# A change to a kernel

A Trainium2 kernel in Tile. Each change is traced through the code before it is run; then its result is given, and at the end why.

## The inputs

From the reference program:

~~~python
D_MODEL = 1024
BATCH = 1
SEQ = 512
DEPTH = 1
N_META = 16
EPS = 1e-6
ATT_HEADS = 8
ATT_HEAD_DIM = 64
ATT_WIDTH = ATT_HEADS * ATT_HEAD_DIM
Q_BLOCK = 128
HGRN_HEADS = 8
HGRN_K = 128
HGRN_V = 128
HGRN_KEY_WIDTH = HGRN_HEADS * HGRN_K
HGRN_WIDTH = HGRN_HEADS * HGRN_V
HGRN_CHUNK = 64
N_GROUPS = 4
EXPERTS_PER_GROUP = 8
N_EXPERTS = N_GROUPS * EXPERTS_PER_GROUP
TOP_K = 2
EXPERT_FF = 512
MOE_BLOCK = 128
IN_SIZES = (ATT_WIDTH, ATT_WIDTH, ATT_WIDTH, ATT_HEADS, HGRN_KEY_WIDTH, HGRN_KEY_WIDTH, HGRN_WIDTH, HGRN_WIDTH, D_MODEL, D_MODEL)
IN_WIDTH = sum(IN_SIZES)
D_FF = 2816
FOURIER_GROUPS = 8
FOURIER_GROUP_DIM = 64
D_FOURIER = FOURIER_GROUPS * FOURIER_GROUP_DIM
D_SCONV = 512
SCONV_WIDTH = 3
DN_HEADS = 4
DN_HEAD_DIM = 128
D_DN = DN_HEADS * DN_HEAD_DIM
DN_CONV_WIDTH = 3
CHUNK = 64
N_BRANCH = 3
PROJ_SIZES = (D_FOURIER, 3 * D_SCONV, 3 * D_DN, D_DN, 2 * DN_HEADS, 2 * DN_HEADS, N_BRANCH * D_MODEL)
_drawn_inputs = setup_inputs
def setup_inputs(seed=0):
    out = dict(first_inputs(seed))
    for name, value in second_inputs(seed + 1).items():
        if name != "x":
            out[name + "_2"] = value
    return out
def setup_inputs(seed=0):
    import zlib
    import numpy as np
    out = dict(_drawn_inputs(seed))
    spreads = {}
    factors = {'hgrn_norm_w': 3.416, 'b_router_group': 6.093, 'b_router_expert': 4.662, 'dn_norm_2': 3.91}
    for name, (base, spread) in spreads.items():
        noise = np.random.default_rng([zlib.crc32(name.encode()), seed]).standard_normal(out[name].shape)
        drawn = base * np.exp(spread * noise) if base else spread * noise
        out[name] = jnp.asarray(drawn.astype(out[name].dtype))
    for name, factor in factors.items():
        out[name] = (out[name] * factor).astype(out[name].dtype)
    return out
~~~

## The kernel

This version passes the check below. Parts that the changes do not touch are left out, as marked.

~~~python
import numpy as np
from contextlib import ExitStack
from itertools import chain
import concourse.bass as bass
import concourse.tile as tile
from concourse import mybir
F32 = mybir.dt.float32
F32R = mybir.dt.float32r
I32 = mybir.dt.int32
U8 = mybir.dt.uint8
BF = mybir.dt.bfloat16
AF = mybir.ActivationFunctionType
OP = mybir.AluOpType
AX = mybir.AxisListType
PSUM = bass.MemoryType.PSUM
P = 128
D = 1024
KT = D // P
NM = 16
S = 512
NT = S // P
T = NM + S
HT = T // 2
EPS = 1e-6
LN_EXP_SET = 6
HEADS = 8
NE = 32
ROWS = 64
OVER = 8
CAP = ROWS
# ... lines 31 to 36 stand in the diff
    VC[_name] = (_n, _w)
    _n += _w
VC_N = _n
VR = {}
_n = 0
for _name, _w in (("br", 36), ("alog", 8), ("dtb", 8), ("nffn", 1024), ("nfinal", 1024), ("g0", 1024)):
    VR[_name] = (_n, _w)
    _n += _w
VR_N = VR["nffn"][0]
def fourier_tables():
    n = np.arange(HT)[None, :]
    tok = np.zeros((P, 2, 5, HT))
    for r in range(2):
        t = 2 * np.arange(HT)[:, None] + r
        a = 2.0 * np.pi * ((t * n) % T) / T
        for j, f in enumerate((np.cos(a), -np.sin(a))):
# ... lines 53 to 58 left out
    for j, f in enumerate((np.cos(a), np.sin(a))):
# ... lines 60 to 62 left out
def shape_constants():
# ... lines 64 to 66 left out
    f = {
        "ident": (p == c),
# ... lines 69 to 72 left out
    fm = {
        "iota": np.broadcast_to(np.arange(256)[None, :], (P, 256)),
        "iotam": np.broadcast_to(np.arange(NE)[None, :] - 64, (P, NE)),
        "g256": np.broadcast_to(4096 - 256 * np.arange(8)[None, :], (P, 8)),
        "slotid": p + 128 * np.arange(NE // 2)[None, :] - 4096,
# ... lines 78 to 87 left out
    for d in (f, fm, fd):
        off, cols, n = {}, [], 0
        for k, v in d.items():
            v = np.asarray(v, np.float32)
            off[k] = (n, v.shape[1])
            cols.append(v)
            n += v.shape[1]
        arrays.append(np.ascontiguousarray(np.concatenate(cols, 1)))
        offs.append(off)
    return arrays, offs
class Builder:
    def __init__(self, nc, tc, io, es, dbg=None):
        self.nc, self.tc, self.io, self.es, self.dbg = nc, tc, io, es, dbg or {}
        self.uid = 0
        self.last_act = None
    def pool(self, name, bufs, es=None, **kw):
        if kw.get("space") is not bass.MemoryType.DRAM:
            kw.setdefault("reuse_waits", "tile")
        return (es or self.es).enter_context(self.tc.tile_pool(name=name, bufs=bufs, **kw))
    def nm(self, s):
        self.uid += 1
        return f"{s}_{self.uid}"
    def t(self, pool, shape, dt=F32, tag=None, name=None):
        n = name or tag
        return pool.tile(list(shape), dt, tag=tag or name, name=self.nm(n))
# ... lines 113 to 119 left out
        self.C = {}
# ... lines 121 to 147 left out
    def constants(self, pool, j):
        src = self.io[f"consts{j}"]
# ... lines 150 to 160 left out
    def pg(self):
        return self.ptile("g", [P, 2, 512])
    def px(self):
        return self.ptile("x", [P, 2, 512])
    def p1(self):
        return self.ptile("s", [P, 512])
# ... lines 167 to 179 left out
    def after(self, i, j):
        self.tc.add_manual_dep(
            i.ins, j.ins.name, mybir.DependencyInfo(mybir.DependencyClass.NoSync, mybir.DependencyReason.DATA), reason="table")
# ... lines 183 to 190 left out
    def slab(self, src, r0, kt, c0, ncol, pool=None, share=False):
# ... lines 192 to 195 left out
        raw = v(wp.tile([P, self.WF], F32, tag="raw", name=self.nm("raw"), bufs=2 if pool else self.raws))
        hi = v(self.t(wp, (P, self.WF), F32R, tag="whi"))
        lo = v(self.t(wp, (P, self.WF), F32R, tag="wlo"))
# ... lines 199 to 210 left out
    def run(steps):
        for _ in steps:
            pass
    def mm3_steps(self, outs, w, kt, c0, m, x, slices, step=2):
        nc = self.nc
        wh, wl = w
# ... lines 217 to 226 left out
    def split(self, hi, lo, src):
        self.nc.scalar.copy(hi, src)
        self.nc.vector.tensor_tensor(lo, src, hi.bitcast(F32), OP.subtract)
    def gemm(self, src, r0, kt, c0, ncols, x, full, evac, slabw=256, big=False):
# ... lines 231 to 236 left out
    def slabs(self, src, r0, kt, c0, ncols):
        wd = min(ncols, self.WF // kt // P * P)
        nxt = self.slab(src, r0, kt, c0, wd)
        for s0 in range(0, ncols, wd):
            w = nxt
            for m in range(0, wd, P):
                if m + P == wd and s0 + wd < ncols:
                    nxt = self.slab(src, r0, kt, c0 + s0 + wd, wd)
                yield w, m, (s0 + m) // P
# ... lines 246 to 262 left out
        nc, tc, io = self.nc, self.tc, self.io
# ... lines 264 to 317 left out
    def interleave(a, b, ratio):
        end = object()
# ... lines 320 to 326 left out
    def mixers(self, es, oes, tiles):
        nc, io, u = self.nc, self.io, self.u
# ... lines 329 to 346 left out
        self.filled, self.hg, self.at, self.late = set(), {}, {}, None
# ... lines 348 to 350 left out
        some = lambda n: [self.gate_item(*g) for _, g in zip(range(n), gates)]
# ... lines 352 to 371 left out
        end = object()
        cores = [hgrn(), att()]
        acc = 0.0
        while cores:
            for c in list(cores):
                if next(c, end) is end:
                    cores.remove(c)
                    if len(cores) == 1:
                        assert self.pairs == 4
                        aes.close()
                        xp = self.gh = self.pool("b1a", 1, oes)
# ... lines 383 to 391 left out
    def filler(self, items):
# ... lines 393 to 398 left out
        nxt = load()
        while nxt:
            f, key, w = nxt
            nxt = load()
            yield from f(w)
            self.filled.add(key)
            nxt = nxt or load()
# ... lines 406 to 408 left out
    def gate_item(self, n, m):
        nc = self.nc
        def ev(p):
# ... lines 412 to 419 left out
            def end():
# ... lines 421 to 425 left out
    def flush(self, after=None):
        end, self.late = self.late, None
# ... lines 428 to 435 left out
        def tile(shape, tag, full, ev):
            def f(w):
                x = self.t(self.aw, shape, tag=tag)
                st.append(x)
                return self.tile_steps(w, KT, 0, self.u, full, lambda p: ev(x, p), not full)
            return f
# ... lines 442 to 463 left out
    def att_setup(self, ap_, es):
        nc, io, C, V = self.nc, self.io, self.C, self.V
# ... lines 466 to 469 left out
        with ExitStack() as e2:
# ... lines 471 to 491 left out
            pr, pm = self.p1(), self.p1()
            nc.tensor.transpose(pm[:8, :NM], ct[:NM, 0], C["ident"][:NM, :NM])
            for i in range(NT):
                nc.tensor.transpose(pr[:8, i * P : (i + 1) * P], ct[:, 1 + i], C["ident"])
# ... lines 496 to 523 left out
    def to_token_major(self, pool, p, dst, j):
# ... lines 525 to 527 left out
        pt, pm = self.p1(), self.p1()
        for i in range(NT):
            nc.tensor.transpose(pt[:, i * P : (i + 1) * P], vf[:, NM + i * P : NM + (i + 1) * P], self.C["ident"])
        nc.tensor.transpose(pm[:NM, :P], vf[:, :NM], self.C["ident"])
# ... lines 532 to 534 left out
        nc, C, cd, ct = self.nc, self.C, self.cd, self.ct
# ... lines 536 to 569 left out
                    nc.tensor.transpose(tp[:, b * P : (b + 1) * P], lg[:, NM + b * P : NM + (b + 1) * P], C["ident"])
                tm = tp[:, 384:] if i < 3 else self.p1()[:, :P]
                nc.tensor.transpose(tm[:NM], lg[:, :NM], C["ident"])
# ... lines 573 to 606 left out
    def hgrn_pair(self, wk, j0, q, vt):
        nc, C, V = self.nc, self.C, self.V
# ... lines 609 to 623 left out
        def small(kx, qx, k0, level):
            pp = self.p1()
            pv = pview(pp, 64)
# ... lines 627 to 640 left out
        while w <= 256:
# ... lines 642 to 659 left out
            elif w == 64:
                pp = self.p1()
                pv = pview(pp, w)
# ... lines 663 to 667 left out
            elif w == 128:
# ... lines 669 to 672 left out
                nc.scalar.copy(sc1, pp[:, :].rearrange("p (m b t) -> p m b t", m=2, b=2))
            else:
                for m in (0, 1):
# ... lines 676 to 678 left out
                    nc.scalar.copy(sc2[:, m], pp[:, :].rearrange("p (b t) -> p b t", b=2))
            yield
            if w == 32:
                for r in (0, 64):
                    nc.scalar.copy(scd[r : r + 64, :, :, r : r + 64], scc[r : r + 64])
            for lo, n in (((0, T),) if w <= 8 else ((NM, S),)):
                pL, pR = halves(pre, lo, n, w)
                sL, sR = halves(suf, lo, n, w)
# ... lines 687 to 691 left out
        qk = wk.tile([P, 2, S], F32, tag="qk", name=self.nm("qk"), bufs=2)
        km = self.t(wk, (P, 2, NM), tag="km")
        e = wk.tile([P, 2, S], F32, tag="e", name=self.nm("e"), bufs=2)
# ... lines 695 to 698 left out
        for m in (0, 1):
# ... lines 700 to 702 left out
            nc.scalar.copy(scm, pp[:NM, :])
            po = self.p1()
            vs = slice(m * P, (m + 1) * P)
# ... lines 706 to 711 left out
            e = wk.tile([P, 2, S], F32, tag="e", name=self.nm("e"), bufs=2)
# ... lines 713 to 720 left out
    def block1_out(self, es):
        nc, io = self.nc, self.io
        fm = lambda d: d.rearrange("(k p) t -> p k t", p=P)
        self.dump("o_a", self.oa, fm)
        wk = self.pool("b1ow", 2, es)
        for w, c, m in self.slabs(io["w_hgrn_out"], 0, KT, 0, D):
            ga = self.t(wk, (P, S), tag="g0")
            nc.sync.dma_start(ga, self.gd[1, m * P : (m + 1) * P])
            gb = self.t(wk, (P, S), tag="g2")
            nc.sync.dma_start(gb, self.gd[2, m * P : (m + 1) * P])
            def ev(p):
                nc.vector.tensor_tensor(gb, gb, p, OP.mult)
                nc.vector.tensor_tensor(ga, ga, gb, OP.add)
                self.split(self.mx[0][:, m], self.mx[1][:, m], ga)
            if m == KT - 1:
# ... lines 736 to 750 stand in the diff
        nc, io, h2 = self.nc, self.io, self.h2
        mh, ml = self.mx
        nc.sync.dma_start(h2, io["x"].rearrange("(i p) d -> p i d", p=P))
# ... lines 754 to 760 stand in the diff
                    for c in range(2):
                        nc.tensor.matmul(acc[i][c], xx[:, k, t], ww[:, c * 512 : (c + 1) * 512],
                                         start=k == 0 and n == 0, stop=k == KT - 1 and n == 2)
            if k == 0:
                yield
        for i in range(NT):
            if i < 2:
                nc.vector.tensor_tensor(self.two(h2[:, i]), self.two(h2[:, i]), big[i], OP.add)
            else:
                for c in range(2):
                    x = h2[:, i, c * 512 : (c + 1) * 512]
                    nc.vector.tensor_tensor(x, x, acc[i][c], OP.add)
        self.dump("h2", h2, lambda d: d.rearrange("(i p) d -> p i d", p=P))
    def pow_rstd(self, dst, ss, scale=1.0 / D):
# ... lines 775 to 777 left out
    def first_of(self, eq, idx, t, x, mx, n):
        nc = self.nc
        b3 = lambda a: a.unsqueeze(2).to_broadcast([P, NT, n])
        iota = lambda k: self.C[k][:, :n].unsqueeze(1).to_broadcast([P, NT, n])
        nc.vector.tensor_tensor(eq, x, b3(mx), OP.is_equal)
        nc.vector.scalar_tensor_tensor(t, eq, -64.0, iota("iota"), OP.mult, OP.add)
        nc.vector.tensor_reduce(idx, t, AX.X, OP.min)
        nc.vector.tensor_tensor(eq, iota("iotam"), b3(idx), OP.is_equal)
    def route(self, rp):
        nc, io, C, V = self.nc, self.io, self.C, self.V
# ... lines 788 to 790 left out
        eb = ExitStack()
        bp = self.pool("routeb", 1, eb, side="right")
        nf = self.t(bp, (P, D), name="nffn")
        nc.sync.dma_start(nf, io["vrow"][:, VR_N : VR_N + D])
# ... lines 795 to 797 left out
        trib = self.t(bp, (P, P), BF, name="tribf")
        nc.vector.tensor_copy(trib, C["tri"][:, 7 : 7 + P])
        oneb = self.t(rp, (P, P), BF, name="onebf")
# ... lines 801 to 805 left out
        for i in range(NT):
            pt = self.pg()
            for k in range(KT):
                nc.tensor.transpose(pt[:, k // 4, (k % 4) * P : (k % 4 + 1) * P], h2[:, i, k * P : (k + 1) * P], C["ident"])
            vT = bp.tile([P, 2, 512], F32, tag="vT", name=self.nm("vT"), bufs=2)
            nc.scalar.copy(vT[:, 0], pt[:, 0])
            nc.vector.tensor_copy(vT[:, 1], pt[:, 1])
# ... lines 813 to 815 left out
            sq = bp.tile([P, D], F32, tag="sq", name=self.nm("sq"), bufs=1)
            nc.scalar.activation(sq, h2[:, i], AF.Square, accum_out=ss[:, i : i + 1])
# ... lines 818 to 820 left out
        for i in range(NT):
            v = bp.tile([P, D], F32, tag="v", name=self.nm("v"), bufs=2)
            if i < 2:
                stt(v, h2[:, i], rs[:, i : i + 1], nf, OP.mult, OP.mult)
            else:
                nc.scalar.mul(v, h2[:, i], rs[:, i : i + 1])
# ... lines 827 to 838 left out
        ts(gt, goh, 1.0, 3.0e38, OP.subtract, OP.mult)
        x = self.t(bp, (P, NT, NE), name="x")
# ... lines 841 to 843 left out
        E = self.t(bp, (P, 2, NT, NE), name="E")
        et = self.t(bp, (P, NT, NE), name="et")
# ... lines 846 to 848 left out
        self.first_of(E[:, 0], idx[:, 0], et, x, m[:, 0], NE)
        stt(x, E[:, 0], -3.0e38, x, OP.mult, OP.add)
        red(m[:, 1], x, AX.X, OP.max)
        self.first_of(E[:, 1], idx[:, 1], et, x, m[:, 1], NE)
        M = self.t(rp, (P, NT, NE), BF, name="M")
# ... lines 854 to 856 left out
        for j in range(1, NT):
            nc.tensor.matmul(pp[:, j * NE : P], oneb, M[:, : NT - j].rearrange("p i e -> p (i e)"), start=False, stop=j == NT - 1)
# ... lines 859 to 869 left out
        last = tt(keyg, key0.rearrange("p a b -> p (a b)").unsqueeze(1).to_broadcast([P, 8, 2 * NT]),
           C["g256"].unsqueeze(2).to_broadcast([P, 8, 2 * NT]), OP.add)
        self.key, self.place, self.keyg = key, place, keyg
        eb.close()
        yield
        ge = self.t(rp, (P, NT, 4), name="ge")
        self.after(tt(ge, g, b3(gm, 4), OP.subtract), last)
# ... lines 877 to 880 left out
        ex = self.t(rp, s4, name="ex")
        self.after(tt(ex, m[:, 1], m[:, 0], OP.subtract), last)
# ... lines 883 to 890 left out
        rows = []
        for n, src in enumerate((key0, gates)):
            r = self.t(kp, (P, 2, S), name=f"row{n}")
            for a in range(2):
                pr = self.p1()
                for i in range(NT):
                    nc.tensor.matmul(pr[:, i * P : (i + 1) * P], src[:, a, i : i + 1].to_broadcast([P, P]), C["ident"], start=True, stop=True)
                nc.scalar.copy(r[:, a], pr[:, :])
            rows.append(r)
        self.rows = rows
        pm = self.p1()
        for i in range(NT):
            nc.tensor.matmul(pm[:, :NE], oneb, M[:, i], start=i == 0, stop=i == NT - 1)
        cnt = self.t(rp, (P, 1), name="cnt")
# ... lines 905 to 939 stand in the diff
        more = [x[:, c] for x in (self.pg(), self.pg()) for c in range(2)] if last else []
        for n in range(2 * NT):
            i, c = n % NT, n // NT
# ... lines 943 to 1082 stand in the diff
        y = y[:ROWS].rearrange("p (c d) -> p c d", c=2)
        rd, kk, kr, kb = (b[:, 896 + 8 * n : 904 + 8 * n].rearrange("p (a i) -> p a i", a=2) for n in range(4))
        rr, base = b[:, 928:929], b[:, 929:930]
        with tc.If(count > CAP):
            ts(rd, self.place, float(CAP), None, OP.is_ge)
            for k in range(2, -(-S // CAP)):
                stt(rd, self.place, float(k * CAP), rd, OP.is_ge, OP.add)
            stt(kk, rd, -float(CAP), self.key, OP.mult, OP.add)
            ts(kk, kk, 4096.0, None, OP.add)
            nc.vector.memset(rr, 0.0)
            with tc.For_i(CAP, count, CAP):
                ts(rr, rr, 1.0, None, OP.add)
                ts(kr, rd, rr, None, OP.is_equal)
                stt(kr, kk, 131072.0, kr, OP.add, OP.mult)
                ts(kr, kr, -131072.0, None, OP.add)
                nc.vector.memset(base, 0.0)
                with tc.For_i(0, NE, 1) as e:
                    ts(kb, kr, base, None, OP.subtract)
                    ts(base, base, float(ROWS), None, OP.add)
                    for i in range(NT):
                        io_ = C["iota"][:, :ROWS]
                        ka, kc = (kb[:, n, i : i + 1] for n in range(2))
                        ga, gb = (self.gates[:, n, i : i + 1] for n in range(2))
                        ts(og[:, i], io_, ka, None, OP.is_equal)
                        ts(ow[:, i], og[:, i], ga, None, OP.mult)
                        ts(t, io_, kc, None, OP.is_equal)
                        tt(og[:, i], og[:, i], t, OP.add)
                        stt(ow[:, i], t, gb, ow[:, i], OP.mult, OP.add)
                    for k in range(KT):
                        pt = self.p1()
                        for i in range(NT):
                            for hl in range(2):
                                nc.tensor.matmul(pt[:, :ROWS], self.v[hl][:, i, k * P : (k + 1) * P].bitcast(F32), og[:, i], start=i == 0 and hl == 0, stop=i == NT - 1 and hl == 1)
                        nc.vector.tensor_copy(xT[:, k], pt[:, :ROWS])
                    ph = self.pg()
                    for k in range(KT):
                        nc.sync.dma_start(w, io["w_expert_in"][bass.ds(e, 1), k * P : (k + 1) * P, :].rearrange("o p d -> p (o d)"))
                        for c in range(2):
                            nc.tensor.matmul(ph[:ROWS, c, :], xT[:, k], w[:, c * 512 : (c + 1) * 512], start=k == 0, stop=k == KT - 1)
                    nc.scalar.activation(hu, ph[:ROWS, 0], AF.Silu)
                    tt(hu, hu, ph[:ROWS, 1], OP.mult)
                    pt = self.p1()
                    for k in range(4):
                        nc.tensor.transpose(pt[:, k * ROWS : (k + 1) * ROWS], hu[:, k * P : (k + 1) * P], C["ident"][:ROWS, :ROWS])
                    nc.vector.tensor_copy(hT, pt[:, : 4 * ROWS].rearrange("p (k s) -> p k s", k=4))
                    py = self.pg()
                    for k in range(4):
                        nc.sync.dma_start(w, io["w_expert_out"][bass.ds(e, 1), k * P : (k + 1) * P, :].rearrange("o p d -> p (o d)"))
                        for c in range(2):
                            nc.tensor.matmul(py[:ROWS, c, :], hT[:, k], w[:, c * 512 : (c + 1) * 512], start=k == 0, stop=k == 3)
                    nc.vector.tensor_copy(y, py[:ROWS])
                    pt = self.p1()
                    for i in range(NT):
                        nc.tensor.transpose(pt[:ROWS, i * P : (i + 1) * P], ow[:, i], C["ident"])
                    nc.vector.tensor_copy(oT, pt[:ROWS])
                    for i in range(NT):
                        pa = self.pg()
# ... lines 1140 to 1142 left out
    def enter(self, xt, tp, rs, split):
        nc, h2 = self.nc, self.h2
        ss = self.t(tp, (P, 2, NT), name="css")
        for j in range(0, NT, 2):
            col = lambda a, n, i: a[:, n, i : i + 1]
            sq = lambda x, n, i: nc.scalar.activation(tp.tile([P, D], BF, tag="sq", name=self.nm("sq"), bufs=1), x, AF.Square, accum_out=col(ss, n, i))
            for i in range(j, j + 2):
                q = sq(h2[:, i], 0, i)
                if i == 0:
                    for x in split[0][0]:
                        self.after(q, x)
            for i in range(j, j + 2):
                m = nc.vector.tensor_tensor(xt[:, i], h2[:, i], self.nrow[:, 0], OP.mult)
                if j:
                    self.after(m, last)
                a = self.t(tp, (P, 1), tag="ca")
                nc.vector.tensor_scalar(a, col(ss, 0, i), EPS / D, EPS * EPS, OP.mult, OP.add)
                q = sq(xt[:, i], 1, i)
                nc.vector.tensor_scalar(col(rs, 1, i), col(ss, 1, i), 1.0 / D, a, OP.mult, OP.add)
                r = nc.gpsimd.tensor_tensor(col(rs, 1, i), col(rs, 1, i), self.mhalf[:, :1], OP.pow)
            for i in range(j, j + 2):
                last = nc.vector.scalar_tensor_tensor(h2[:, i], xt[:, i], col(rs, 1, i), self.nrow[:, 1], OP.mult, OP.mult)
            if j == 0:
                for x in split[1][0]:
                    self.after(x, q)
                yield
            for x in split[1][1][j // 2 : j // 2 + 1]:
                self.after(x, r)
        self.pow_rstd(rs[:, 0], ss[:, 0])
    def meta2(self):
        nc = self.nc
        x = self.t(self.cp, (P, KT, NM), name="meta2x")
        es = ExitStack()
# ... lines 1176 to 1187 left out
        es.close()
    def to_features(self, src, i, put):
        pt = self.pg()
        for k in range(KT):
            self.nc.tensor.transpose(pt[:, k // 4, (k % 4) * P : (k % 4 + 1) * P], src[:, k * P : (k + 1) * P], self.C["ident"])
        for a in range(2):
            put(4 * a, pt[:, a].rearrange("p (k t) -> p k t", k=4))
    def enter_steps(self, h, x, xt, rs):
        nc = self.nc
        c = lambda i: slice(NM + i * P, NM + (i + 1) * P)
        for i in range(NT):
            self.to_features(self.h2[:, i], i, lambda k, p: self.split(x[0][:, k : k + 4, c(i)], x[1][:, k : k + 4, c(i)], p))
            if i:
                yield
        for i in range(NT):
            nc.scalar.mul(xt[:, i], xt[:, i], rs[:, 0, i : i + 1])
            self.to_features(xt[:, i], i, lambda k, p: nc.scalar.copy(h[:, k : k + 4, c(i)], p))
            yield
    def vrow(self, name):
        a, w = VR[name]
        return self.vr[:, a : a + w]
    def block1_all(self, h2es):
        nc = self.nc
        with ExitStack() as e2:
            wo = self.proj_residual(self.block1(e2, h2es))
            next(wo)
            self.wes.close()
# ... lines 1215 to 1229 stand in the diff
                    rp = self.pool("route", 1, e4, side="right")
                    routing = self.route(rp)
                    next(routing)
                    with ExitStack() as e5:
                        self.experts(e5, early, routing)
                we.close()
                self.nrow = self.t(self.pool("nrow", 1, h2es, side="right"), (P, 2, D), name="nrow")
                nc.sync.dma_start(self.nrow, self.io["vrow"][:, VR_N + D :].rearrange("p (a d) -> p a d", a=2))
                self.ses = ExitStack()
                self.stream(self.ses, 2048, 2, "right")
                for tag in ("wlo", "whi", "raw"):
                    self.wp.tile([P, self.WF], F32, tag=tag, name=self.nm(tag), bufs=2)
                self.ffn_first(self.io["ffn1_wi_2"])
    def block2(self):
        nc, V, io = self.nc, self.V, self.io
# ... lines 1245 to 1247 left out
        with ExitStack() as es:
            self.hd = self.t(self.pool("b2d", 1, es, space=bass.MemoryType.DRAM), (D, S), name="hd")
            xp = self.pool("b2x", 1, es)
            x = (self.t(xp, (P, KT, T), F32R, name="x2h"), self.t(xp, (P, KT, T), F32R, name="x2l"))
            self.u2 = x
            fes, res = ExitStack(), ExitStack()
            hes, ses = ExitStack(), self.ses
# ... lines 1255 to 1257 left out
            xt = acc.rearrange("p k t -> p (k t)")[:, : NT * D].rearrange("p (i d) -> p i d", i=NT)
            with ExitStack() as e2:
# ... lines 1260 to 1262 left out
                next(enter)
                nc.sync.dma_start(h[:, :, :NM], io["m2T"].rearrange("(k p) t -> p k t", p=P))
                self.split(x[0][:, :, :NM], x[1][:, :, :NM], self.meta)
                pre = self.enter_steps(h, x, xt, rs)
                next(pre)
                self.run(enter)
# ... lines 1269 to 1271 left out
            first = []
            uf = lambda j: lambda: first.append(self.slab(io["w_in_2"], 0, KT, 256 * j, 256, share=True))
            spill = lambda half, a, b: nc.sync.dma_start(fm(self.hd)[:, :, max(a - NM, 0) : b - NM], h[:, :, max(a, NM) : b])
            ch = [self.norm_chain(h, acc, T, j, gh[:, 8:16], g(2), x, spill) for j in range(2)]
            step = lambda c: lambda: next(c, None)
            self.weave(gemm, [(3, step(ch[0])), (9, uf(0)), (14, step(ch[0])), (15, uf(1))])
            fes.close()
            def leave():
                self.dump("hb1", h, fm)
                res.close()
                hes.close()
                ses.close()
                self.release_h2()
                self.h = self.merged = self.t(self.pool("b2r", 1, es, side="right"), (P, KT, S), name="hres")
            gemm, acc = self.mixer2(res, ses, ch[1], first, leave)
            xp = self.pool("b2z", 1, es)
            x3 = (self.t(xp, (P, KT, S), F32R, name="x3h"), self.t(xp, (P, KT, S), F32R, name="x3l"))
            h = self.h
            ch = [self.norm_chain(h, acc, S, j, g(3), g(4), x3, None) for j in range(2)]
            self.first = []
            fw = lambda c: lambda: self.first.append(self.slab(io["ffn2_wi_2"], 0, KT, c, 256, share=True))
# ... lines 1293 to 1322 left out
        for _ in steps:
# ... lines 1324 to 1326 left out
        for _, f in calls:
# ... lines 1328 to 1390 left out
        self.first, parts = [], []
# ... lines 1392 to 1395 left out
    def ffn(self, es, n, x, H, acc, wi, wo, pre):
        nc = self.nc
        tp = self.pool("fft", 2, es)
        def finish(i, sa, su, view, half):
            a, b = self.cols(n, half)[0][0], self.cols(n, half)[-1][1]
            nc.vector.tensor_tensor(view(sa), view(sa), su, OP.mult)
            self.split(H[0][:, i, a:b], H[1][:, i, a:b], sa[:, a:b])
        def unit(i, w, half=None, ahead=None):
            if half is None:
                for m in (0, 1):
                    sa = self.t(tp, (P, n), tag="sa")
                    def ev(p, view):
                        self.last_fn = nc.scalar.activation(view(sa), p, AF.Silu)
                    yield from self.prod(w[1], KT, m * P, x, n, half, ev)
                    if m and ahead:
                        ahead()
                    yield from self.prod(w[0], KT, m * P, x, n, half, lambda p, view: finish(i + m, sa, p, view, half))
            else:
                su = [self.t(tp, (P, n), tag="su") for _ in range(2)]
                for m in (0, 1):
                    yield from self.prod(w[0], KT, m * P, x, n, half, lambda p, view: nc.scalar.copy(view(su[m]), p))
                for m in (0, 1):
                    sa = self.t(tp, (P, n), tag="sa")
                    def ev(p, view):
                        nc.scalar.activation(view(sa), p, AF.Silu)
                        finish(i + m, sa, view(su[m]), view, half)
                    yield from self.prod(w[1], KT, m * P, x, n, half, ev)
# ... lines 1423 to 1428 left out
        for part, nf in enumerate(parts):
            end = part == len(parts) - 1
            gate = None
            for s0 in range(0, nf, 2):
                c0 = (f0 + s0) * P
                nxt = []
# ... lines 1435 to 1442 left out
            def tile(w, k, half=None):
                def ev(p, view):
                    a = acc[:, k]
                    if part == 0:
                        nc.scalar.copy(view(a), p)
                    else:
                        nc.vector.tensor_tensor(view(a), view(a), p, OP.add)
                    if end:
                        self.square_sum(a, n, k, half)
                return self.prod(w, nf, k % 2 * P, H, n, half, ev)
            ws = []
            nxt = gate
            for k in range(0, KT, 2):
# ... lines 1456 to 1460 left out
                if k + 2 < KT:
                    nxt = self.slab(wo, f0 * P, nf, (k + 2) * P, 256)
# ... lines 1463 to 1471 left out
    def mixer2(self, res, ses, pre, first, leave):
        nc, io = self.nc, self.io
        fm = lambda d: d.rearrange("(k p) t -> p k t", p=P)
        m = [a[:, :, :S] for a in self.u2]
        with ExitStack() as es:
# ... lines 1477 to 1486 left out
            def tile(w, k, half=None):
                def ev(p, view):
                    nc.scalar.copy(view(acc[:, k]), p)
                    self.square_sum(acc[:, k], S, k, half)
                return self.prod(w, KT, k % 2 * P, m, S, half, ev)
            ws = []
# ... lines 1493 to 1507 left out
        nc, io = self.nc, self.io
# ... lines 1509 to 1523 left out
        nc, io = self.nc, self.io
# ... lines 1525 to 1541 left out
    def fourier(self, pre, first, leave):
        nc, io, C = self.nc, self.io, self.C
        with ExitStack() as es:
            uf = self.t(self.pool("fou", 1, es), (P, 4, 2, HT), name="uf")
            def tile(j, half):
                (a, b), = self.cols(T, half)
                def ev(p, view):
                    nc.scalar.copy(uf[:, j, :, a // 2 : b // 2].rearrange("p r t -> p t r"), p.rearrange("p (t r) -> p t r", r=2))
                return self.prod(first[j // 2], KT, j % 2 * P, self.u2, T, half, ev)
# ... lines 1551 to 1558 left out
            xp = self.pool("fo", 1, es)
# ... lines 1560 to 1598 left out
            last = None
            for j in range(4):
# ... lines 1601 to 1604 left out
                last = a
# ... lines 1606 to 1613 left out
    def sconv(self):
        nc, io, V = self.nc, self.io, self.V
        two = self.two
        with ExitStack() as es:
            xp = self.pool("sc", 1, es)
# ... lines 1619 to 1642 left out
    def few_rows(self, pool, w, n, x):
        nc, C = self.nc, self.C
        wp = self.t(pool, (P, KT, n), name="fww")
        nc.sync.dma_start(wp, w.rearrange("(k p) c -> p k c", p=P))
        ws = self.t(pool, (P, KT, 2 * n), F32R, name="fwh")
        self.split(ws[:, :, :n], ws[:, :, n:], wp)
        sel = self.t(pool, (P, n), name="fsel")
        nc.vector.tensor_tensor(sel, C["ident"][:, :n], C["ident"][:, n : 2 * n], OP.add)
# ... lines 1651 to 1658 left out
        pt = self.p1()
# ... lines 1660 to 1668 left out
    def dn_scalars(self, kp, dp):
        nc, io, C, R = self.nc, self.io, self.C, self.R2
        with ExitStack() as e2:
# ... lines 1672 to 1691 left out
            pv = v(pc[:, :40])
# ... lines 1693 to 1717 left out
            pr = self.pg()
            rows = self.t(fp, (8, 5, P), name="gcr")
# ... lines 1720 to 1722 left out
                nc.tensor.transpose(pr[:8, i // 4, (i % 4) * P : (i % 4) * P + n], gc[:n, i], C["ident"][:n, :n])
# ... lines 1724 to 1730 left out
    def delta_net(self, es, pre, first, leave):
        nc, io, C, V = self.nc, self.io, self.C, self.V
# ... lines 1733 to 1775 left out
        def features():
            pend, last = [], None
            for part in (2, 1, 0):
                for w, mo, j in self.slabs(io["w_in_2"], 0, KT, 2048 + part * 512, 512):
# ... lines 1780 to 1785 left out
                    pend = []
# ... lines 1787 to 1794 left out
                    last = nc.scalar.activation(dst, dst, AF.Silu)
# ... lines 1796 to 1816 left out
        xp = self.pool("dno", 1, es)
        y = (self.t(xp, (P, H, S), F32R, name="ydh"), self.t(xp, (P, H, S), F32R, name="ydl"))
        with ExitStack() as e2:
# ... lines 1820 to 1823 left out
            for j in range(H):
                sqs.append(tp.tile([P, S], F32, tag="osq", name=self.nm("osq"), bufs=4))
# ... lines 1826 to 1844 left out
    def dn_transpose(self, x, dst, j):
        nc, C = self.nc, self.C
        pm, pt = self.p1(), self.p1()
        nc.tensor.transpose(pm[:NM, :P], x[:, :NM], C["ident"])
        for i in range(NT):
            nc.tensor.transpose(pt[:, i * P : (i + 1) * P], x[:, NM + i * P : NM + (i + 1) * P], C["ident"])
        nc.vector.tensor_copy(dst[:NM, 0, j * P : (j + 1) * P], pm[:NM, :P])
        nc.scalar.copy(dst[:, 1:, j * P : (j + 1) * P], pt[:, :].rearrange("p (a b) -> p a b", a=4))
    def dn_core(self, es):
# ... lines 1854 to 1861 left out
        for i in range(NT):
            last = i == NT - 1
            a, b = self.dn_batch(1 + i, 0, last), self.dn_batch(NT - i, 1, last)
            end = object()
            while (next(a, end) is not end) + (next(b, end) is not end):
                yield
    def dn_inverse(self, U, n, d):
        nc, C, w_ = self.nc, self.C, self.dw
# ... lines 1870 to 1900 left out
        for l in range(1, nl):
# ... lines 1902 to 1909 left out
            py = v2(self.p1())
# ... lines 1911 to 1929 left out
        py = v1(self.p1())
# ... lines 1931 to 1935 left out
    def dn_batch(self, c, d, last=False):
        nc, C, tc = self.nc, self.C, self.tc
# ... lines 1938 to 1980 left out
        pv = self.p1()
# ... lines 1982 to 2060 left out
def build(nc, tc, io, dbg=None, stop=99):
# ... lines 2062 to 2078 left out
    arrays, io = {}, {"const_off": off}
# ... lines 2080 to 2082 left out
        io[name] = nc.dram_tensor(f"in_{name}_dram", a.shape, mybir.dt.from_np(a.dtype), kind="ExternalInput").ap()
# ... lines 2084 to 2088 left out
~~~

## The check

Each version is built for the chip and then run in the instruction-level simulator with its race detector on. The run must end, and the outputs must be finite and agree with the reference within bounds. A version can fail by a data race, a semaphore race, a deadlock, NaN or inf, wrong values, a read of memory that it has not written, or a refusal by the build. The simulator fills memory that was never written with NaN and refuses most reads of bytes that still belong to an earlier tile. Tile gives a tile its slot at its first write; tiles of one tag take their slots in the order in which the code first writes them, while other ready work may be reordered; a deadlock over slots is found when the kernel is built.

## Change 1, to the kernel above

~~~diff
--- before.py
+++ after.py
@@ -31,6 +31,7 @@
 HL = 4
 EARLY = 7
 RAWS = 10
+RAWS2 = 12
 VC = {}
 _n = 0
 for _name, _w in (("nmix", 8), ("lb", 16), ("hnorm", 1), ("fb", 8), ("gains", 48), ("sconv", 12), ("dnconv", 36), ("dnorm", 1), ("nffn", 8)):
@@ -736,15 +737,21 @@
                 first = self.slab(io["w_o"], 0, 1, 0, D)
             self.tile_mm(w, KT, c, self.oh, False, ev)
         return first
-    def expert_slab(self, src, pool=None, share=False):
-        raw = self.raw_slab(src, pool)
+    def split_slab(self, src):
+        raw = self.t(self.mr, (P, D), tag="raw")
+        self.nc.sync.dma_start(raw, src)
         hi = self.mw.tile([P, D], F32R, tag="whi", name=self.nm("whi"), bufs=HL)
         lo = self.mw.tile([P, D], F32R, tag="wlo", name=self.nm("wlo"), bufs=HL)
-        self.hi_copy = self.nc.scalar.copy(hi, raw)
-        self.lo_sub = (self.nc.gpsimd if share else self.nc.vector).tensor_tensor(lo, raw, hi.bitcast(F32), OP.subtract)
+        self.split(hi, lo, raw)
         return hi, lo
-    def raw_slab(self, src, pool=None):
-        raw = (pool or self.mr).tile([P, D], F32, tag="raw", name=self.nm("raw"), bufs=EARLY if pool else RAWS)
+    def raw_tile(self):
+        n, self.nraw = self.nraw, self.nraw + 1
+        early = 9 <= n < 9 + EARLY
+        m = (n if n < 9 else n - EARLY) % (RAWS + RAWS2)
+        pool = self.early if early else self.mr if m < RAWS else self.mr2
+        return self.t(pool, (P, D), tag="raw")
+    def raw_slab(self, src):
+        raw = self.raw_tile()
         self.nc.sync.dma_start(raw, src)
         return raw
     def proj_residual(self, first):
@@ -754,7 +761,7 @@
         big = [self.pg() for _ in range(2)]
         acc = [[x[:, c] for c in range(2)] for x in big] + [[self.p1() for c in range(2)] for _ in range(2)]
         for k in range(KT):
-            wh, wl = self.expert_slab(io["w_o"][k * P : (k + 1) * P]) if k else [a[:, 0] for a in first]
+            wh, wl = self.split_slab(io["w_o"][k * P : (k + 1) * P]) if k else [a[:, 0] for a in first]
             for i in range(NT):
                 t = slice(i * P, (i + 1) * P)
                 for n, (xx, ww) in enumerate(((mh, wh), (mh, wl), (ml, wh))):
@@ -905,35 +912,22 @@
         red(cnt, pm[:, :NE], AX.X, OP.max)
         self.maxcount = self.t(kp, (P, 1), I32, name="maxcount")
         nc.vector.tensor_copy(self.maxcount, cnt)
-    def gather(self, xp, G, dve=False):
+    def gather(self, xp, G):
         nc, C = self.nc, self.C
         og = xp.tile([P, NT, 256], F32R, tag="og", name=self.nm("og"), bufs=1)
         for i in range(NT):
             a, b = (self.keyg[:, G, n * NT + i : n * NT + i + 1] for n in range(2))
             o = og[:, i]
-            if G > 1:
-                t = xp.tile([P, 256], F32, tag="ot", name=self.nm("ot"), bufs=1)
-                nc.gpsimd.tensor_scalar(o, C["iota"][:, :256], a, None, OP.is_equal)
-                nc.gpsimd.tensor_scalar(t, C["iota"][:, :256], b, None, OP.is_equal)
-                nc.gpsimd.tensor_tensor(o, o.bitcast(F32), t, OP.add)
-            else:
-                nc.vector.tensor_scalar(o, C["iota"][:, :256], a, None, OP.is_equal)
-                nc.vector.scalar_tensor_tensor(o, C["iota"][:, :256], b, o.bitcast(F32), OP.is_equal, OP.add)
-        sx = [xp.tile([P, KT, 2, 2, 64], F32R, tag="sx", name=self.nm("sx"), bufs=3) for _ in range(2)]
+            nc.vector.tensor_scalar(o, C["iota"][:, :256], a, None, OP.is_equal)
+            nc.vector.scalar_tensor_tensor(o, C["iota"][:, :256], b, o.bitcast(F32), OP.is_equal, OP.add)
+        sx = xp.tile([P, KT, 256], F32, tag="sx", name=self.nm("sx"), bufs=1)
         yield sx
         for k in range(KT):
-            p = self.p1()
+            p = self.p1()[:, :256]
             for hl in range(2):
                 for i in range(NT):
-                    nc.tensor.matmul(p[:, hl * 256 : hl * 256 + 256], self.v[hl][:, i, k * P : (k + 1) * P], og[:, i], start=i == 0, stop=i == NT - 1)
-            pv = p[:, :].rearrange("p (a j e s) -> p j e a s", a=2, j=2, e=2)
-            for j in range(2):
-                if j and not G:
-                    nc.vector.tensor_copy(sx[j][:, k], pv[:, j])
-                else:
-                    c = nc.scalar.copy(sx[j][:, k], pv[:, j])
-                    if G:
-                        self.after(c, self.hi_copy)
+                    nc.tensor.matmul(p, self.v[hl][:, i, k * P : (k + 1) * P], og[:, i], start=hl == 0 and i == 0, stop=hl == 1 and i == NT - 1)
+            (nc.vector.tensor_copy if k % 2 else nc.scalar.copy)(sx[:, k], p)
             yield
     def scatter(self, ys, last=False):
         nc, h2 = self.nc, self.h2
@@ -943,140 +937,105 @@
             p = more.pop(0) if last and 2 <= n < 6 else self.p1()
             for a, (os_, y) in enumerate(ys):
                 for hl in range(2):
-                    m = nc.tensor.matmul(p, os_[:, i * P : (i + 1) * P], y[c][:, hl], start=a == 0 and hl == 0, stop=a == len(ys) - 1 and hl == 1)
-                    if last:
-                        self.after(m, self.last_product)
+                    nc.tensor.matmul(p, os_[:, i * P : (i + 1) * P], y[c][:, hl], start=a == 0 and hl == 0, stop=a == len(ys) - 1 and hl == 1)
             x = h2[:, i, c * 512 : (c + 1) * 512]
-            c = nc.vector.tensor_tensor(x, x, p, OP.add)
-            if not last:
-                self.after(c, self.lo_sub)
+            nc.vector.tensor_tensor(x, x, p, OP.add)
             yield
     def experts(self, es, early, routing):
         nc, io, C = self.nc, self.io, self.C
         xp = self.pool("ex", 2, es, side="right")
-        self.units = []
-        def unit():
-            while self.units and next(self.units[0], self) is self:
-                self.units.pop(0)
-        def finish(yp, pr, hu, routing=None):
-            last = pr == NE // 2 - 1
+        self.nraw = 0
+        def side_by_side(out, x, ws, c, k, n):
+            for e in range(2):
+                o = slice(64 * e, 64 * e + 64)
+                nc.tensor.matmul(out[o], x[:, o], ws[e][:, c * 512 : (c + 1) * 512], start=k == 0, stop=k == n - 1)
+        def slabs(src, pr, k):
+            return [self.raw_slab(io[src][2 * pr + e][k * P : (k + 1) * P]) for e in range(2)]
+        def one_hot(pr):
+            os_ = yp.tile([P, S], F32R, tag="os", name=self.nm("os"), bufs=3)
+            sid = C["slotid"][:, pr : pr + 1]
+            kr, gr = self.rows
+            t = yp.tile([P, S], F32, tag="ost", name=self.nm("ost"), bufs=1)
+            nc.gpsimd.tensor_scalar(os_, kr[:, 0], sid, None, OP.is_equal)
+            nc.gpsimd.tensor_scalar(t, kr[:, 1], sid, None, OP.is_equal)
+            nc.gpsimd.tensor_tensor(os_, os_.bitcast(F32), t, OP.add)
+            gs = self.t(yp, (P, 1), tag="gs")
+            junk = yp.tile([P, 2, S], BF, tag="junk", name=self.nm("junk"), bufs=1)
+            nc.vector.scalar_tensor_tensor(junk, kr, sid, gr, OP.is_equal, OP.mult, accum_out=gs)
+            return os_, gs
+        def hidden_features(hu):
             pt = self.p1()
             for k in range(4):
-                nc.tensor.transpose(pt[:, k * P : (k + 1) * P], hu[:, 0, k * P : (k + 1) * P], C["ident"])
+                nc.tensor.transpose(pt[:, k * P : (k + 1) * P], hu[:, k * P : (k + 1) * P], C["ident"])
             hT = self.t(yp, (P, 4, P), tag="hT")
             nc.scalar.copy(hT, pt[:, :].rearrange("p (k s) -> p k s", k=4))
+            return hT
+        def gated(py, gs):
+            t = yp.tile([P, 2, 512], F32R, tag="y", name=self.nm("y"), bufs=4)
+            nc.scalar.mul(t[:, 0], py, gs)
+            nc.vector.scalar_tensor_tensor(t[:, 1], py, gs, t[:, 0].bitcast(F32), OP.mult, OP.subtract)
+            return t
+        def second(pr, hT, os_, gs):
             py = self.pg()
-            py = [py[:, 0], self.pg()[:, 0] if last else py[:, 1]]
-            w = []
-            def product(k, c):
-                for e in range(2):
-                    o = slice(64 * e, 64 * e + 64)
-                    self.last_product = nc.tensor.matmul(py[c][o], hT[:, k, o], w[2 * k + e][:, c * 512 : (c + 1) * 512], start=k == 0, stop=k == 3)
             for k in range(4):
-                for e in range(2):
-                    w.append(self.raw_slab(io["w_expert_out"][pr * 2 + e][k * P : (k + 1) * P]))
-                    if e == 0:
-                        yield
-                product(k, 0)
-                if not last:
-                    product(k, 1)
-                if k == 1:
-                    if routing:
-                        self.run(routing)
-                    os_ = yp.tile([P, S], F32R, tag="os", name=self.nm("os"), bufs=3)
-                    sid = C["slotid"][:, pr : pr + 1]
-                    kr, gr = self.rows
-                    t = yp.tile([P, S], F32, tag="ost", name=self.nm("ost"), bufs=1)
-                    nc.gpsimd.tensor_scalar(os_, kr[:, 0], sid, None, OP.is_equal)
-                    nc.gpsimd.tensor_scalar(t, kr[:, 1], sid, None, OP.is_equal)
-                    nc.gpsimd.tensor_tensor(os_, os_.bitcast(F32), t, OP.add)
-                    gs = self.t(yp, (P, 1), tag="gs")
-                    junk = yp.tile([P, 2, S], BF, tag="junk", name=self.nm("junk"), bufs=1)
-                    nc.vector.scalar_tensor_tensor(junk, kr, sid, gr, OP.is_equal, OP.mult, accum_out=gs)
-                if k < 3:
-                    yield
-            y = []
-            for c in range(2):
-                if last and c:
-                    for k in range(4):
-                        product(k, 1)
-                t = yp.tile([P, 2, 512], F32R, tag="y", name=self.nm("y"), bufs=4)
-                nc.scalar.mul(t[:, 0], py[c], gs)
-                nc.vector.scalar_tensor_tensor(t[:, 1], py[c], gs, t[:, 0].bitcast(F32), OP.mult, OP.subtract)
-                y.append(t)
-            done.append((os_, y))
-            yield
+                ws = slabs("w_expert_out", pr, k)
+                for c in range(2):
+                    side_by_side(py[:, c], hT[:, k], ws, c, k, 4)
+            return os_, [gated(py[:, c], gs) for c in range(2)]
         self.banks(3, 0, 2)
         nxt = self.gather(xp, 0)
         sx = next(nxt)
-        next(nxt)
-        next(nxt)
-        self.units.append(nxt)
-        done, end = [], None
-        slabs = (
-            self.expert_slab(io["w_expert_in"][x][k * P : (k + 1) * P], self.early if x == 1 and k >= KT - EARLY else None, x < 2 and k % 3 == 2)
-            for x in range(NE) for k in range(KT)
-        )
-        nxt_slab = next(slabs)
+        self.run(nxt)
+        done, pend = [], None
         for pr in range(NE // 2):
-            if pr % 2 == 1 and pr < NE // 2 - 1:
-                nxt = self.gather(xp, pr // 2 + 1)
-                sx2 = next(nxt)
-                self.units.append(nxt)
-            elif pr % 2 == 0 and pr:
-                sx = sx2
-                self.units.append(self.scatter(done))
-                done = []
-            hu = self.t(xp, (P, 2, 512), tag="hu")
-            lot = xp.tile([P, 2, 512], F32, tag="lot", name=self.nm("lot"), bufs=1)
-            for e in range(2):
-                ph = self.pg()
-                for k in range(KT):
-                    w = nxt_slab
-                    nxt_slab = next(slabs, None)
-                    x = sx[pr % 2][:, k, e].rearrange("p a s -> p (a s)")
-                    for n, ww in enumerate(w):
-                        for c in range(2):
-                            nc.tensor.matmul(ph[:, c, :], x, ww[:, c * 512 : (c + 1) * 512], start=k == 0 and n == 0, stop=k == KT - 1 and n == 1)
-                    if pr == NE // 2 - 1:
-                        if e * KT + k in range(1, 9):
-                            next(end)
-                        if e * KT + k == 8:
-                            self.units.append(self.scatter(done))
-                            done = []
-                        if k % 2:
-                            unit()
-                    elif k % 2 and end is not None:
-                        next(end)
-                    elif pr == 0 or k % 2 == 0:
-                        unit()
-                a, b = slice(64 * e, 64 * e + 64), slice(64 - 64 * e, 128 - 64 * e)
+            last = pr == NE // 2 - 1
+            ph = self.pg()
+            for k in range(KT):
+                if k == 2 and pend:
+                    done.append(second(*pend))
+                ws = slabs("w_expert_in", pr, k)
                 for c in range(2):
-                    nc.scalar.copy(lot[a, c], ph[b, c])
-                    nc.vector.tensor_tensor(hu[a, c], ph[a, c], lot[a, c], OP.add)
-            while self.units and pr < NE // 2 - 1:
-                unit()
+                    side_by_side(ph[:, c], sx[:, k, pr % 2 * P : pr % 2 * P + P], ws, c, k, KT)
             if pr == 0:
                 early.close()
                 yp = self.pool("exy", 2, es)
                 for tag, w, bufs in (("y", 1024, 4), ("os", S, 3), ("hT", S, 2), ("gs", 1, 2), ("ost", S, 1), ("junk", S, 1)):
                     yp.tile([P, w], F32, tag=tag, name=self.nm(tag), bufs=bufs)
-            nc.scalar.activation(hu[:, 0], hu[:, 0], AF.Silu)
-            nc.vector.tensor_tensor(hu[:, 0], hu[:, 0], hu[:, 1], OP.mult)
-            end = finish(yp, pr, hu, routing if pr == 0 else None)
+                self.run(routing)
+            hu = self.t(xp, (P, 512), tag="hu")
+            nc.scalar.activation(hu, ph[:, 0], AF.Silu)
+            nc.vector.tensor_tensor(hu, hu, ph[:, 1], OP.mult)
+            if last:
+                units = self.scatter(done)
+                done = []
+            elif pr % 2:
+                units = self.gather(xp, pr // 2 + 1)
+                sx = next(units)
+            else:
+                units = self.scatter(done) if pr else iter(())
+                done = []
+            for _ in range(3):
+                next(units, None)
+            hT = hidden_features(hu)
+            pend = (pr, hT) + one_hot(pr)
+            self.run(units)
             if pr == OVER:
                 self.overflow()
-        while self.units:
-            unit()
-        self.run(end)
-        self.run(self.scatter(done, True))
+        pr, hT, os_, gs = pend
+        ws = [slabs("w_expert_out", pr, k) for k in range(4)]
+        y = []
+        for c in range(2):
+            py = self.pg()[:, 0]
+            for k in range(4):
+                side_by_side(py, hT[:, k], ws[k], c, k, 4)
+            y.append(gated(py, gs))
+        self.run(self.scatter([(os_, y)], True))
         self.banks(2, 0, 4)
     def overflow(self):
         nc, tc, io, C = self.nc, self.tc, self.io, self.C
         tt, ts, stt = nc.vector.tensor_tensor, nc.vector.tensor_scalar, nc.vector.scalar_tensor_tensor
         count = nc.values_load(self.maxcount[0:1, 0:1], min_val=0, max_val=S)
-        a, b = (self.mw.tile([P, D], F32, tag="whi", name=self.nm(f"ov{n}"), bufs=HL) for n in "ab")
-        w, y = (self.mw.tile([P, D], F32, tag="wlo", name=self.nm(f"ov{n}"), bufs=HL) for n in "wy")
+        a, b, w, y = (self.raw_tile() for _ in range(4))
         og, ow = (a[:, n * 256 : n * 256 + 256].rearrange("p (i r) -> p i r", i=NT) for n in range(2))
         xT, oT = a[:, 512:].rearrange("p (k r) -> p k r", k=KT), a[:ROWS, 512:]
         hu, hT, t = b[:ROWS, :512], b[:, 512:768].rearrange("p (k r) -> p k r", k=4), b[:, 768 : 768 + ROWS]
@@ -1215,15 +1174,17 @@
             with ExitStack() as e3:
                 vp = self.pool("moev", 1, e3)
                 self.keep = self.pool("keep", 1, e3)
-                we = ExitStack()
-                self.mw = self.pool("moew", 1, we)
-                self.mr = self.pool("moer", 1, we)
+                we, ws = ExitStack(), ExitStack()
+                self.mr = self.pool("moer", RAWS, we)
+                self.mw = self.pool("moew", 1, ws)
                 self.run(wo)
                 e2.close()
                 self.constants(vp, 1)
                 self.vr = self.t(vp, (P, VR_N), name="vrow")
                 nc.sync.dma_start(self.vr, self.io["vrow"][:, :VR_N])
                 self.v = (self.t(vp, (P, NT, D), F32R, name="vh"), self.t(vp, (P, NT, D), F32R, name="vl"))
+                ws.close()
+                self.mr2 = self.pool("moer2", RAWS2, we)
                 early = ExitStack()
                 self.early = self.pool("early", 1, early)
                 with ExitStack() as e4:
~~~

### Trace

1. Hunks in order.
 - New constant `RAWS2 = 12`.
 - `expert_slab` becomes `split_slab`: raw from `self.mr`, hi/lo from `self.mw`.
 - `raw_tile` picks pool `early`, `mr` or `mr2` by the counter `nraw`; `raw_slab` DMAs into it.
 - `proj_residual` calls `split_slab`.
 - `gather` always uses the Vector one-hot; `sx` becomes F32 [128, 8, 256] with bufs=1; hi and lo accumulate in one 256-column PSUM group.
 - `scatter` loses its manual orders.
 - `experts` is rewritten: F32 products of two experts on column halves, with the second product delayed into the next pair.
 - `overflow` takes four raw tiles.
 - `block1_all` gives `moer` pool bufs RAWS, closes `moew` early and opens `moer2` with 12.

2. `split_slab`: k = 1..7 give seven tiles of tag `raw` in `mr`. `self.t` passes no bufs, so the pool's 10 hold. `first` supplies k = 0. `self.split` runs `scalar.copy(hi, src)` then a Vector subtract, the same arithmetic as before. Each hi/lo has 4 slots and is released by its matmuls.

3. `raw_tile` numbering. `self.nraw = 0` is set in `experts` before any slab.
 - Pair 0 takes n = 0..15: 0..8 give m = n < 10, so `mr`; 9..15 go to `early`.
 - n = 16 gives m = 9, still `mr`; 17..28 give m = 10..21, exactly 12 tiles in `mr2`; n = 29 gives m = 0.
 - `early.close()` comes after pair 0's k loop, when n = 16. No later n returns to `early`.

4. How many slots has `early`? It is opened by `self.pool("early", 1, early)`, and the old call's `bufs=EARLY if pool` is gone. So seven tiles share one slot. Is that a deadlock?
 - k = 5 needs tiles 10 and 11 together. Code order of the products is (c0,e0,w10), (c0,e1,w11), (c1,e0,w10), (c1,e1,w11).
 - Tile 11's DMA needs tile 10 released, thus (c1,e0) done, which is written after (c0,e1), which needs tile 11. In strict code order on TensorE this would be a cycle.
 - Does anything force that order? (c1,e0) writes bank 1 of `ph`, partitions 0-63; (c0,e1) writes bank 0, partitions 64-127. They share no bytes, no bank and no operand but `sx`, which both only read. No manual dependency joins them.
 - The scheduler may place other ready work first, so (c1,e0) can be issued while (c0,e1) lacks its operand. Tile 10 then frees, 11 loads, and (c0,e1), (c1,e1) follow.
 - Same-bank order, (k5,c1,e0) after (k4,c1,e1), needs only tile 9, loaded earlier. k = 6 with 12/13 and k = 7 with 14/15 repeat the pattern. The dependency graph has no cycle; the cost is lost prefetch. This remains the weakest place, since it relies on reordering.

5. `gather`. Group G covers 256 slots, four experts of 64. The old view was `(a j e s)` with a = hi/lo, j = pair, e = expert. The new column index is j*128 + e*64 + s, and `sx[:, k, pr % 2 * P : ...]` followed by `x[:, o]` selects it. `start=hl == 0 and i == 0` opens one group per bank, closed at hl = 1, i = 3. The sum hi + lo goes to an F32 tile and both product operands are F32. The Vector one-hot is the branch formerly used for G = 0, so its operands are legal.

6. `sx` has one slot. At pr = 1 all eight k products are emitted before `gather(xp, 1)` makes the new tile. Its first copy waits for the release of the old one, which depends on those products and on earlier work. `og` is reused likewise after the preceding group's products.

7. `side_by_side`. For e = 0 the output is partitions 0-63, for e = 1 partitions 64-127. Does the second `start` wipe the first's written-bits? The Trainium skill's PSUM page states that a first matmul clears its bank over the 32-partition quadrants it writes; the two halves write quadrants 0-1 and 2-3. The TensorE page gives the column tile from the output's start partition, 0 or 64, both legal. Both use full-K rows, hence no differing row tiles.

8. Pair bookkeeping.
 - pr 0: no `pend`, empty units, `pend` = 0.
 - pr 1: at k = 2 `done` = [0]; gather 1.
 - pr 2: `done` = [0,1], scattered, then rebound to a new list while the generator keeps the old one.
 - pr 13: gather 7, the last of the 8 groups in `keyg`.
 - pr 14: scatter [12,13].
 - pr 15: `last` is tested first, so scatter [14] and no gather 8.
 - Tail: pair 15 alone. Every pair is added once.

9. Slots in `exy`. `os`: at pr 2, os0 and os1 are held and os2 takes the third slot; os3 at pr 3 needs os0, whose scatter is already emitted. `y` = 4: pairs 0 and 1 fill it, pair 2's come after the scatter. `gs` and `hT` have 2 and hold one pending plus one new. The helpers read `yp`, bound at pr 0 before the first call.

10. First reads. `self.run(routing)` is placed before `one_hot(0)`, which reads `self.rows`; `self.maxcount` is also written there, before `overflow` at pr = 8. Gather 0 needs `keyg` and `v`, set before routing's first yield.

11. PSUM. `banks(3, 0, 2)`: `ph` and `py` take at most two pairs, `p1` has two banks. The tail takes two `pg` for py and two for `more`; the fourth waits for the first py, released by its `gated` reads. `ph[:, 0]` and `ph[:, 1]` sit in different banks, and Tile orders any same-bank readers on two engines.

12. `overflow`: n = 208, m = 201 % 22 = 3, so `mr` positions 3..6, four distinct slots of ten. Each is [128, 1024] F32, so the views up to column 930 fit. Pair 8's pending hT, os and gs are in other tiles.

13. Pools. `ws.close()` ends `moew`, the last of that group opened and last used by `wo`. `moer2` then opens before `early`, and `we` closes after both `exy` and `early`. Space: left 40+48+30 against 40+32+30 KiB; the right pool falls from about 41 to 16 KiB. With `early` open the left is 92 against 100 KiB. Net use shrinks.

14. Removed attributes `hi_copy`, `lo_sub`, `last_product`, `units` have no printed reader left. The removed `after` calls were NoSync orders only, so no data edge goes with them.

15. Weighing: no fault in values, bits or lifetimes is found. The riskiest access is the pair of early tiles sharing one slot in pair 0; the products' separate banks and the freedom to reorder ready work close it. If that freedom were missing, the build would report a slot deadlock. The forecast is a pass.

Verdict before the run: it passes the check (chance of passing: 69 in 100).

### Result

The version deadlocked.

~~~text
DeadlockException: Deadlock detected!
Tile og_1172_6815 (needed by I-6816, InstTensorScalarPtr from kernel.py::921) is waiting for a slot of tag 'og' of pool 'ex' (bufs=1); all of that tag's slots are held by og_1084_6433.
Tile raw_1024_6227 (needed by I-6228, InstDMACopy from kernel.py::755) is waiting for a slot of tag 'raw' of pool 'early' (bufs=1); all of that tag's slots are held by raw_1023_6225.
Tile raw_1106_6556 (needed by I-6557, InstDMACopy from kernel.py::755) is waiting for a slot of tag 'raw' of pool 'moer2' (bufs=12); all of that tag's slots are held by raw_1061_6344, raw_1062_6346, raw_1063_6352, raw_1064_6354, raw_1065_6360, raw_1066_6362, raw_1067_6368, raw_1068_6370, raw_1101_6539, raw_1102_6541, raw_1103_6547, raw_1104_6549.
Tile raw_1154_6744 (needed by I-6745, InstDMACopy from kernel.py::755) is waiting for a slot of tag 'raw' of pool 'moer' (bufs=10); all of that tag's slots are held by raw_1113_6582, raw_1116_6594, raw_1117_6596, raw_1118_6602, raw_1119_6604, raw_1120_6610, raw_1121_6612, raw_1122_6618, raw_1123_6620, raw_1124_6626.
If the tiles on a line above must be live at the same time, raise bufs= for their tag or give some of them another tag.
  line 2046, in kernel: with tile.TileContext(nc) as tc:
~~~

## Trying a fix

Step 4 found the cycle and dismissed it: raw_1023_6225 keeps the only slot of `early` (bufs=1), and raw_1024_6227, its adjacent partner, waits at I-6228. The hoped-for reordering did not free it. The pool needs `EARLY` slots; the og, `moer` and `moer2` lines fit later work behind pair 0.

~~~diff
--- before.py
+++ after.py
@@ -1187,5 +1187,5 @@
                 self.mr2 = self.pool("moer2", RAWS2, we)
                 early = ExitStack()
-                self.early = self.pool("early", 1, early)
+                self.early = self.pool("early", EARLY, early)
                 with ExitStack() as e4:
                     rp = self.pool("route", 1, e4, side="right")
~~~

`raw_tile` sends exactly seven tiles, n = 9 to 15, to `early`, so seven slots end every wait there. The new risk is space: 28 KiB instead of 4 makes the left pools 116 KiB, below the 118 KiB they reach once `exy` opens, but beside `routeb`, which is then still open, 16 KiB above the passing version. The right pools later need 25 KiB less. The one-slot tags `og` and `sx` are released by products written earlier, so no second cycle is expected from them. Chance of passing: 85 in 100.

The patched version passed the check.

The run confirms that seven slots in `early` end the deadlock and that the space suffices; the patched version was not run on a chip. The patch cures the fault for the check. It adds no order and takes back nothing of the change but the single slot of `early`; that gives up the 24 KiB which a single slot would have saved. No printed line shows another pool left short of its count.

## Why change 1 failed

The slots of a tag must cover the tiles that are live together, and an assumed reordering is no substitute. The rule follows from the loop over `c` around `side_by_side`, which uses both tiles of a step in each column half, and from the build's refusal. Before the change, `raw_slab` passed `bufs=EARLY if pool` itself, whatever count the pool had, and a raw tile in `early` was read only by the copy and the subtraction of `expert_slab`, so its release did not wait for products with the next slab.

On a chip. The build stops while the instructions are being ordered, so no program exists and nothing reaches a chip.

The trace in hindsight. Step 4 found the exact place, then dismissed it: "The dependency graph has no cycle; the cost is lost prefetch." It assumed that the c = 1 product of the first tile may overtake the c = 0 product of the second because banks and bytes differ. That other ready work may be reordered does not establish this for products of one `ph` tile, and no printed line grants it. Step 15 rested the forecast on the same freedom.

The printed code showed the risk: seven tiles were routed to a pool opened with 1, beside `RAWS` and `RAWS2` for its siblings, and step 4 itself noted the lost `bufs`. The recounted figures of two other steps stand: n = 208 and m = 3 in step 12, and 92 against 100 KiB in step 13, where the 92 counts the single 4 KiB slot. In the patched version that 92 becomes 116.

To carry over. When a change moves a slot count from the tile call to the pool, compare each pool's count with the tiles one step holds together. If code order closes a cycle over a slot, do not clear it by assuming a reordering that is not shown to happen, such as one of products into one PSUM tile.
